# A change to a kernel

A Trainium2 kernel in Tile for eight cores. Each change is traced through the code before it is run; then its result is given, and at the end why.

## The inputs

From the reference program:

~~~python
D_MODEL = 2048
BATCH = 1
SEQ = 256
DEPTH = 2
CHUNK = 64
N_META = 16
N_A_LAYERS = DEPTH // 2
N_B_LAYERS = DEPTH - N_A_LAYERS
SSD_EXPAND = 2
SSD_D_INNER = SSD_EXPAND * D_MODEL
SSD_HEADDIM = 64
SSD_HEADS = SSD_D_INNER // SSD_HEADDIM
SSD_GROUPS = 8
SSD_HEADS_PER_GROUP = SSD_HEADS // SSD_GROUPS
SSD_STATE = 128
SSD_CONV = 4
SSD_CONV_DIM = SSD_D_INNER + 2 * SSD_GROUPS * SSD_STATE
SSD_IN_DIM = SSD_D_INNER + SSD_CONV_DIM + SSD_HEADS
SB_HEAD_DIM = 128
SB_HEADS = D_MODEL // SB_HEAD_DIM
SB_WIDTH = SB_HEADS * SB_HEAD_DIM
Q_BLOCK = 128
FFN_HIDDEN = -(-8 * D_MODEL // (3 * 256)) * 256
EPS = 1e-6
kernel_name = "yoco_ssd_stickbreaking_hybrid"
_drawn_inputs = setup_float32
def setup_float32(seed: int = 0) -> dict:
    key = jax.random.key(0)
    ks = jax.random.split(key, 24)
    f32 = jnp.float32
    def nrm(k, shape, scale):
        return jax.random.normal(k, shape, f32) * scale
    x = nrm(ks[0], (BATCH, SEQ, D_MODEL), 1.0)
    meta_tokens = nrm(ks[1], (N_META, D_MODEL), 1.0)
    norm_mix = 1.0 + nrm(ks[2], (DEPTH, D_MODEL), 0.02)
    norm_ffn = 1.0 + nrm(ks[3], (DEPTH, D_MODEL), 0.02)
    ssd_in_proj = nrm(ks[4], (N_A_LAYERS, D_MODEL, SSD_IN_DIM), D_MODEL ** -0.5)
    ssd_conv_w = nrm(ks[5], (N_A_LAYERS, SSD_CONV, SSD_CONV_DIM), SSD_CONV ** -0.5)
    ssd_conv_b = nrm(ks[6], (N_A_LAYERS, SSD_CONV_DIM), 0.02)
    dt0 = jnp.exp(jax.random.uniform(ks[7], (N_A_LAYERS, SSD_HEADS), f32,
                                     math.log(1e-3), math.log(1e-1)))
    ssd_dt_bias = dt0 + jnp.log(-jnp.expm1(-dt0))
    ssd_a_log = jnp.log(jax.random.uniform(ks[8], (N_A_LAYERS, SSD_HEADS), f32, 1.0, 16.0))
    ssd_d = 1.0 + nrm(ks[9], (N_A_LAYERS, SSD_HEADS), 0.02)
    ssd_norm = 1.0 + nrm(ks[10], (N_A_LAYERS, SSD_D_INNER), 0.02)
    ssd_out_proj = nrm(ks[11], (N_A_LAYERS, SSD_D_INNER, D_MODEL), SSD_D_INNER ** -0.5)
    kv_norm = 1.0 + nrm(ks[12], (D_MODEL,), 0.02)
    w_kv = nrm(ks[13], (D_MODEL, 2 * SB_WIDTH), D_MODEL ** -0.5)
    sb_w_q = nrm(ks[14], (N_B_LAYERS, D_MODEL, SB_WIDTH), D_MODEL ** -0.5)
    sb_w_o = nrm(ks[15], (N_B_LAYERS, SB_WIDTH, D_MODEL), SB_WIDTH ** -0.5)
    ffn_gate_up = nrm(ks[16], (DEPTH, D_MODEL, 2 * FFN_HIDDEN), D_MODEL ** -0.5)
    ffn_down = nrm(ks[17], (DEPTH, FFN_HIDDEN, D_MODEL), FFN_HIDDEN ** -0.5)
    final_norm = 1.0 + nrm(ks[18], (D_MODEL,), 0.02)
    return {"x": x, "meta_tokens": meta_tokens, "norm_mix": norm_mix, "norm_ffn": norm_ffn,
            "ssd_in_proj": ssd_in_proj, "ssd_conv_w": ssd_conv_w, "ssd_conv_b": ssd_conv_b,
            "ssd_dt_bias": ssd_dt_bias, "ssd_a_log": ssd_a_log, "ssd_d": ssd_d,
            "ssd_norm": ssd_norm, "ssd_out_proj": ssd_out_proj, "kv_norm": kv_norm,
            "w_kv": w_kv, "sb_w_q": sb_w_q, "sb_w_o": sb_w_o, "ffn_gate_up": ffn_gate_up,
            "ffn_down": ffn_down, "final_norm": final_norm}
def setup_float32(seed=0):
    import zlib
    import numpy as np
    out = dict(_drawn_inputs(seed))
    spreads = {}
    factors = {'norm_ffn': 3.654,
     'ssd_d': 4.469,
     'ssd_norm': 3.376,
     'kv_norm': 19.421,
     'final_norm': 8.083}
    for name, (base, spread) in spreads.items():
        noise = np.random.default_rng([zlib.crc32(name.encode()), seed]).standard_normal(out[name].shape)
        drawn = base * np.exp(spread * noise) if base else spread * noise
        out[name] = __import__('jax').numpy.asarray(drawn.astype(out[name].dtype))
    for name, factor in factors.items():
        out[name] = (out[name] * factor).astype(out[name].dtype)
    return out
def setup_inputs():
    return {k: jnp.asarray(v).astype(jnp.bfloat16) for k, v in setup_float32(0).items()}
~~~

## The kernel

This version passes the check below. Parts that the changes do not touch are left out, as marked.

~~~python
from contextlib import ExitStack
import ml_dtypes
import numpy as np
import concourse.bass as bass
from concourse import mybir
BF = mybir.dt.bfloat16
FH = mybir.dt.float16
F32 = mybir.dt.float32
AF = mybir.ActivationFunctionType
ALU = mybir.AluOpType
AX = ("core_a", "core_b", "hbm")
GROUPS = [list(range(8))]
EPS = 1e-6
L = 272
HALVES = ((0, 144), (144, 128))
CHUNKS = ((0, 16), (16, 128), (144, 128))
def input_shard_spec():
    return {
        "norm_ffn": (None, AX),
                "final_norm": (AX,),
        "ssd_norm": (None, AX),
        "ssd_d": (None, AX),
        "ssd_dt_bias": (None, AX),
        "ssd_a_log": (None, AX),
        "ssd_out_proj": (None, None, AX),
        "sb_w_q": (None, None, AX),
        "sb_w_o": (None, None, AX),
        "ffn_down": (None, None, AX),
    }
def const_table():
    i = np.arange(128)
    r, c = i[:, None], i[None, :]
    mats = [
        (r == c),
        (r <= c),
        (r > c),
        -(r >= c).astype(np.float32),
        (r < c),
        np.where(r >= c, -1e30, 0.0),
        np.full((128, 128), 1.0 / 2048.0),
        np.full((128, 128), -1.0),
        np.full((128, 128), 1.0),
    ]
    return np.concatenate([np.asarray(m, np.float32) for m in mats], axis=1).astype(
        ml_dtypes.bfloat16
    )
def kernel(tc, ins, outs):
    nc = tc.nc
    with ExitStack() as es:
        es.enter_context(tc.manual_schedule(engines={getattr(mybir.EngineType, e) for e in ("PE", "SP", "Activation", "DVE", "Pool")}))
        _body(tc, nc, ins, outs[0], es)
def _body(tc, nc, ins, out, es):
    V, S, P, T, SP = nc.vector, nc.scalar, nc.gpsimd, nc.tensor, nc.sync
    wp = es.enter_context(tc.sbuf_pool(name="wp", bufs=1))
    cp = es.enter_context(tc.sbuf_pool(name="cp", bufs=1))
    ap_ = es.enter_context(tc.sbuf_pool(name="act", bufs=1))
    pm = es.enter_context(tc.psum_pool(name="pm", bufs=4))
    pq = es.enter_context(tc.psum_pool(name="pq", bufs=4))
    early = ExitStack()
    tp = early.enter_context(tc.sbuf_pool(name="early", bufs=1))
    front = ExitStack()
    fp = front.enter_context(tc.sbuf_pool(name="front", bufs=1, side="right"))
    def acc():
        return pm.tile([128, 512], F32, name="ps_mm", tag="mm")
    def sm():
        return pq.tile([128, 512], F32, name="ps_sm", tag="sm")
    epst = cp.tile([128, 1], F32, name="epst")
    V.memset(epst[:], EPS)
    def ln_set():
        S.preload_act_table_set("natural_log_exp_and_others")
    def tanh_set():
        S.preload_act_table_set("exp_and_others")
    def rsqrt(dst, src, scale=1.0):
        S.activation(dst, src, AF.Ln, bias=epst[0 : dst.shape[0], :], scale=scale)
        S.activation(dst, dst, AF.Exp, scale=-0.5)
    def dep(later, earlier):
        tc.add_manual_dep(
            later.ins, earlier.ins.name,
            mybir.DependencyInfo(mybir.DependencyClass.Sync, mybir.DependencyReason.DATA),
            reason="weight pacing",
        )
    hist = []
    def wload(dst, src, pace=3):
        d = SP.dma_start(out=dst, in_=src)
        if pace and len(hist) >= pace:
            dep(d, hist[-pace])
        hist.append(d)
    blk = {}
    def open_block(outs, n):
        close_block()
        st = ExitStack()
        cc = st.enter_context(tc.collective(replica_groups=GROUPS, shared_outs=outs, sems=n))
        blk.update(st=st, cc=cc, k=0)
    def close_block():
        if blk.get("st"):
            blk["st"].close()
            blk["st"] = None
    def send(items):
        cc, k0 = blk["cc"], blk["k"]
        blk["k"] += len(items)
        incs = []
        for k, (d, s_, dims) in enumerate(items):
            f, r = dims.split(" ", 1)
            pat = f"R {dims} -> S {f} R {r}" if f != "1" else f"R p {r} -> S (R p) {r}"
            incs.append(cc.remote_dma_broadcast_einops(d, s_, remote_sem=cc.sems[k0 + k], repeat=pat))
        for k, (d, _, _) in enumerate(items):
            cc.wait_inc(cc.sems[k0 + k], incs[k], acquire=[d])
    xin = wp.tile([128, 3, 2048], BF, name="xin", tag="wgu1")
    xm, xt = xin[0:16, 2, :], xin[:, 0:2, :]
    SP.dma_start(out=xt[:, 0, :], in_=ins["x"][0, 0:128, :])
    SP.dma_start(out=xt[:, 1, :], in_=ins["x"][0, 128:256, :])
    SP.dma_start(out=xm, in_=ins["meta_tokens"][:, :])
    pid = SP.partition_id()
    gpid = P.partition_id()
    warm = fp.tile([128, 512], BF, name="warm", tag="pre")
    V.memset(warm[:], 0.0)
    pw = sm()
    for _ in range(14):
        T.matmul(pw[:], warm[:, 0:128], warm[:], start=True, stop=True)
    ln_set()
    ctab = nc.inline_tensor(const_table(), name="consts")
    ctv = ctab[:, :].rearrange("p (a f) -> p a f", f=128)
    cst = cp.tile([128, 9, 128], BF, name="cst")
    S.dma_start(out=cst[:, 0, :], in_=ctv[:, 0, :])
    IDN, TRI, U, NL, SU, NEG, MEAN, NONE, ONES = (cst[:, i, :] for i in range(9))
    stk = cp.tile([24, 128], BF, name="stk")
    stm = cp.tile([16, 128], BF, name="stm")
    stl = cp.tile([80, 128], BF, name="stl")
    def rows(ap):
        return ap.rearrange("(a p) -> a p", p=128)
    cw, cb = ins["ssd_conv_w"], ins["ssd_conv_b"]
    S.dma_start(out=stm[:], in_=rows(ins["norm_mix"][0, :]))
    for k in range(4):
        P.dma_start(out=stk[4 * k : 4 + 4 * k, :], in_=rows(cw[0, k, bass.ds(gpid * 512, 512)]))
    P.dma_start(out=stk[16:20, :], in_=cw[0, :, bass.ds(gpid * 128 + 4096, 128)])
    P.dma_start(out=stk[20:24, :], in_=cw[0, :, bass.ds(gpid * 128 + 5120, 128)])
    dtb = cp.tile([128, 8], BF, name="dtb")
    alog = cp.tile([128, 8], BF, name="alog")
    dsk = cp.tile([128, 4], BF, name="dsk")
    dv = ins["ssd_d"][0:1, :].rearrange("o (i h) -> o h i", h=2)
    with nc.allow_non_contiguous_dma(reason="8 head scalars"):
        P.dma_start(out=dsk[0:64, :], in_=dv[:, 0, :].to_broadcast([64, 4]))
        P.dma_start(out=dsk[64:128, :], in_=dv[:, 1, :].to_broadcast([64, 4]))
    cbr = cp.tile([1, 6, 128], BF, name="cbr")
    P.dma_start(
        out=cbr[:, 0:4, :], in_=cb[0:1, bass.ds(gpid * 512, 512)].rearrange("o (a p) -> o a p", p=128)
    )
    P.dma_start(out=cbr[:, 4, :], in_=cb[0:1, bass.ds(gpid * 128 + 4096, 128)])
    P.dma_start(out=cbr[:, 5, :], in_=cb[0:1, bass.ds(gpid * 128 + 5120, 128)])
    xo = fp.tile([128, 2, 256], BF, name="xo")
    xom = fp.tile([16, 256], BF, name="xom")
    P.dma_start(
        out=xo[:], in_=ins["x"][0, :, bass.ds(gpid * 256, 256)].rearrange("(t p) c -> p t c", p=128)
    )
    P.dma_start(out=xom[:], in_=ins["meta_tokens"][:, bass.ds(gpid * 256, 256)])
    gfin = cp.tile([128, 256], BF, name="gfin")
    P.dma_start(out=gfin[:], in_=ins["final_norm"][:].unsqueeze(0).to_broadcast([128, 256]))
    ip = ins["ssd_in_proj"][0].rearrange("(k p) c -> p k c", p=128)
    w_bc = wp.tile([128, 16, 264], BF, name="w_bc", tag="wbc")
    w_x = wp.tile([128, 16, 512], BF, name="w_x", tag="wx")
    w_z = wp.tile([128, 16, 512], BF, name="w_z", tag="wz")
    for q in range(4):
        ks = slice(4 * q, 4 * q + 4)
        wload(w_x[:, ks, :], ip[:, ks, bass.ds(pid * 512 + 4096, 512)], 0)
        if q == 1:
            SP.dma_start(out=w_bc[:, :, 256:264], in_=ip[:, :, bass.ds(pid * 8 + 10240, 8)])
            SP.dma_start(out=dtb[:], in_=ins["ssd_dt_bias"][0:1, :].to_broadcast([128, 8]))
            SP.dma_start(out=alog[:], in_=ins["ssd_a_log"][0:1, :].to_broadcast([128, 8]))
            SP.dma_start(out=cst[:, 1:9, :], in_=ctv[:, 1:9, :])
    for q in range(2):
        ks = slice(8 * q, 8 * q + 8)
        wload(w_bc[:, ks, 0:128], ip[:, ks, bass.ds(pid * 128 + 8192, 128)], 0)
    for q in range(2):
        ks = slice(8 * q, 8 * q + 8)
        wload(w_bc[:, ks, 128:256], ip[:, ks, bass.ds(pid * 128 + 9216, 128)], 0)
    for q in range(4):
        ks = slice(4 * q, 4 * q + 4)
        wload(w_z[:, ks, :], ip[:, ks, bass.ds(pid * 512, 512)], 0)
    SP.dma_start(out=stl[0:4, :], in_=ins["norm_ffn"][:, :].rearrange("l (a p) -> (l a) p", p=128))
    SP.dma_start(out=stl[4:8, :], in_=rows(ins["ssd_norm"][0, :]))
    SP.dma_start(out=stl[32:48, :], in_=rows(ins["kv_norm"][:]))
    SP.dma_start(out=stl[64:80, :], in_=rows(ins["norm_mix"][1, :]))
    w_out = wp.tile([128, 8, 4, 256], BF, name="w_out")
    wo_ = ins["ssd_out_proj"][0].rearrange("(r i p) c -> p r i c", i=4, p=128)
    for q in range(4):
        rs = slice(2 * q, 2 * q + 2)
        wload(w_out[:, rs], wo_[:, rs], 3)
    GC = ((0, 256), (256, 448))
    def load_gu(layer, gi):
        src = ins["ffn_gate_up"][layer].rearrange("(k p) c -> p k c", p=128)
        c0, cn = GC[gi]
        w = wp.tile([128, 16, 2, cn], BF, name=f"w_gu{layer}{gi}", tag=f"wgu{gi}")
        nq = 2 + 2 * gi
        for q in range(nq):
            ks = slice(16 // nq * q, 16 // nq * (q + 1))
            wload(w[:, ks, 0, :], src[:, ks, bass.ds(pid * 704 + c0, cn)])
            wload(w[:, ks, 1, :], src[:, ks, bass.ds(pid * 704 + 5632 + c0, cn)])
        return w
    def load_dn(layer, gate=None, gate3=None):
        w = dp.tile([128, 8, 6, 256], BF, name=f"w_dn{layer}", tag="wdn", bufs=1)
        src = ins["ffn_down"][layer].rearrange("(r f) c -> f r c", f=704)
        for i in range(5):
            wload(w[:, :, i, :], src[i * 128 : i * 128 + 128])
            if i == 0 and gate is not None:
                dep(hist[-1], gate)
            if i == 3 and gate3 is not None:
                dep(hist[-1], gate3)
        wload(w[0:64, :, 5, :], src[640:704])
        return w
    idf = cp.tile([128, 128], F32, name="idf")
    idh = cp.tile([128, 128], FH, name="idh")
    onef = cp.tile([8, 128], F32, name="onef")
    V.memset(onef[:], 1.0 / 2048.0)
    onr = cp.tile([1, 144], FH, name="onr")
    V.memset(onr[:], 1.0)
    gv = cp.tile([128, 80], F32, name="gv")
    gssd = cp.tile([128, 4], F32, name="gssd")
    dgd = tp.tile([128, 4, 128], BF, name="dgd")
    dskf = cp.tile([128, 4], F32, name="dskf")
    aneg = cp.tile([128, 8], F32, name="aneg")
    ss0 = cp.tile([128, 3, 2], F32, name="ss0")
    V.memset(ss0[:], 1.0)
    junk = fp.tile([128, 2048], BF, name="junk", tag="dgc")
    def square_v(dst, src, jk):
        V.scalar_tensor_tensor(jk, src, 1.0, src, op0=ALU.mult, op1=ALU.mult, accum_out=dst)
    def square_s(dst, src, jk):
        S.activation(jk, src, AF.Square, accum_out=dst)
    SQ = 1408
    r0 = cp.tile([128, 3], F32, name="r0")
    xn, xnm = xt.bitcast(FH), xm.bitcast(FH)
    def sq_row(dst, src, n):
        square_s(dst[:, 0:1], src[:, 0:SQ], junk[0:n, 0:SQ])
        square_v(dst[:, 1:2], src[:, SQ:], junk[0:n, SQ:])
    def norm_row(j, src, dst, n):
        sq_row(ss0[0:n, j, :], src, n)
        V.tensor_tensor(r0[0:n, j : j + 1], ss0[0:n, j, 0:1], ss0[0:n, j, 1:2], op=ALU.add)
        rsqrt(r0[0:n, j : j + 1], r0[0:n, j : j + 1], 1.0 / 2048.0)
        V.tensor_scalar(dst, src, r0[0:n, j : j + 1], None, op0=ALU.mult)
    uT = [fp.tile([128, 16, n], FH, name=f"uT{h}") for h, (t0, n) in enumerate(HALVES)]
    gc = cp.tile([128, 40], F32, name="gc")
    def transpose_in(src, m, dst):
        per = min(8, 1024 // m)
        for b in range(16 // per):
            pt = pq.tile([128, 1024], FH, name="pt", tag="sm")
            for k in range(per):
                kt = b * per + k
                T.transpose(pt[:, k * m : k * m + m], src[:, kt * 128 : kt * 128 + 128], idh[0:m, 0:m])
            if b == 0:
                V.tensor_tensor(
                    dst[:, b * per : b * per + per, :], pt[:, 0 : per * m].rearrange("p (k t) -> p k t", t=m),
                    gc[:, b * per : b * per + per].unsqueeze(2).to_broadcast([128, per, m]), op=ALU.mult,
                )
            else:
                for k in range(per):
                    kt = b * per + k
                    S.activation(dst[:, kt, :], pt[:, k * m : k * m + m], AF.Copy, scale=gc[:, kt : kt + 1])
    norm_row(1, xt[:, 0, :], xn[:, 0, :], 128)
    V.tensor_copy(idh[:], IDN)
    pst = pq.tile([128, 1024], BF, name="pst", tag="sm")
    T.transpose(pst[:, 0:16], stm[:], IDN[0:16, 0:16])
    V.tensor_copy(gc[:, 0:16], pst[:, 0:16])
    norm_row(2, xt[:, 1, :], xn[:, 1, :], 128)
    transpose_in(xn[:, 0, :], 128, uT[0][:, :, 16:144])
    norm_row(0, xm, xnm, 16)
    transpose_in(xn[:, 1, :], 128, uT[1][:])
    transpose_in(xnm, 16, uT[0][:, :, 0:16])
    w_gu0 = [load_gu(0, 0), load_gu(0, 1)]
    pre = fp.tile([128, 6, L + 3], FH, name="pre", tag="pre")
    V.memset(pre[:, :, 0:3], 0.0)
    dt8 = cp.tile([128, 3, 8], F32, name="dt8")
    dA = cp.tile([128, 3, 8], FH, name="dA")
    dtv = cp.tile([128, 3, 8], F32, name="dtv")
    dab = cp.tile([128, 3, 8], F32, name="dab")
    S.activation(aneg[:], alog[:], AF.Exp)
    V.tensor_scalar(aneg[:], aneg[:], -1.0, None, op0=ALU.mult)
    pd = sm()
    for j, (h, t0) in enumerate(((0, 0), (0, 16), (1, 0))):
        for kt in range(16):
            T.matmul(
                pd[:, 8 * j : 8 * j + 8], uT[h][:, kt, t0 : t0 + 128], w_bc[:, kt, 256:264],
                start=(kt == 0), stop=(kt == 15),
            )
    def b3(ap):
        return ap.unsqueeze(1).to_broadcast([128, 3, 8])
    V.tensor_tensor(dtv[:], pd[:, 0:24].rearrange("p (j h) -> p j h", h=8), b3(dtb[:]), op=ALU.add)
    S.activation(dab[:], dtv[:], AF.Abs)
    S.activation(dab[:], dab[:], AF.Exp, scale=-1.0)
    S.activation(dab[:], dab[:], AF.Ln, bias=1.0)
    V.scalar_tensor_tensor(dtv[:], dtv[:], 0.0, dab[:], op0=ALU.max, op1=ALU.add)
    V.tensor_scalar(dt8[:], dtv[:], 0.125, None, op0=ALU.mult)
    V.tensor_tensor(dA[:], dtv[:], b3(aneg[:]), op=ALU.mult)
    dgc = fp.tile([128, 4, 6, 128], BF, name="dgc", tag="dgc")
    pst = pq.tile([128, 1024], BF, name="pst3", tag="sm")
    T.transpose(pst[:, 0:24], stk[:], IDN[0:24, 0:24])
    V.tensor_copy(gc[:, 16:40], pst[:, 0:24])
    for i in (0, 1, 2, 3, 4, 5):
        for k in range(4):
            o = 16 + 4 * k + i if i < 4 else 32 + 4 * (i - 4) + k
            V.tensor_scalar(dgc[:, k, i, :], IDN, gc[:, o : o + 1], None, op0=ALU.mult)
    def bc_heads(ap, n, w):
        return ap.unsqueeze(2).to_broadcast([n, 8, w])
    dax, vv, dec, e1, e2 = {}, {}, {}, {}, {}
    el = None
    def prep(j):
        t0, n = CHUNKS[j]
        dax[j] = fp.tile([128, 8, 64], FH, name=f"dax{j}", tag="dax", bufs=2)
        V.tensor_copy(dax[j][0:n], bc_heads(dA[0:n, j, :], n, 64))
        vv[j] = fp.tile([128, 8, n], FH, name=f"vv{j}", tag="vv" if j else "vv0", bufs=1)
        P.tensor_tensor(
            vv[j][0:n], bc_heads(dA[0:n, j, :], n, n),
            TRI[0:n, 0:n].unsqueeze(1).to_broadcast([n, 8, n]), op=ALU.mult,
        )
    prep(0)
    prep(1)
    def decays(j):
        t0, n = CHUNKS[j]
        daxf = dax[j][:].rearrange("p h d -> p (h d)")
        if j > 0:
            pe = sm()
            for i in range(4):
                T.matmul(
                    pe[:, i * n : i * n + n], daxf[0:n, i * 128 : i * 128 + 128], TRI[0:n, 0:n],
                    start=True, stop=True,
                )
            e1[j] = tp.tile([128, 4, n], FH, name=f"e1{j}")
            S.activation(e1[j][:], pe[:, 0 : 4 * n].rearrange("p (i q) -> p i q", q=n), AF.Exp)
        if j < 2:
            p2 = sm()
            T.matmul(p2[0:n, 0:8], U[0:n, 0:n], dA[0:n, j, :], start=True, stop=True)
            e2[j] = tp.tile([128, 8], F32, name=f"e2{j}")
            S.activation(e2[j][0:n, :], p2[0:n, 0:8], AF.Exp)
        dec[j] = tp.tile([128, 8, n], FH, name=f"dec{j}")
        for hh in range(2):
            pseg = sm()
            hs = slice(4 * hh, 4 * hh + 4)
            pv = pseg[0:n, 0 : 4 * n].rearrange("p (h q) -> p h q", q=n)
            T.matmul(pv, U[0:n, 0:n], vv[j][0:n, hs, :], start=True, stop=True)
            S.activation(dec[j][0:n, hs, :], pv, AF.Exp)
        if j == 1:
            nonlocal el
            pl = sm()
            T.matmul(pl[:, 0:512], ONES[0:n, :], daxf[0:n, :], start=True, stop=True)
            el = tp.tile([128, 512], FH, name="el")
            S.activation(el[:], pl[:, 0:512], AF.Exp)
    act = [tp.tile([128, 6, n], FH, name=f"act{h}") for h, (t0, n) in enumerate(HALVES)]
    zg = [tp.tile([128, 4, n], FH, name=f"zg{h}") for h, (t0, n) in enumerate(HALVES)]
    def in_tile(i, h):
        t0, n = HALVES[h]
        ps = acc()
        for kt in range(16):
            w = (
                w_x[:, kt, i * 128 : i * 128 + 128]
                if i < 4
                else w_bc[:, kt, (i - 4) * 128 : (i - 4) * 128 + 128]
            )
            T.matmul(ps[:, 0:n], w, uT[h][:, kt, :], start=(kt == 0), stop=(kt == 15))
        if i % 2:
            S.copy(pre[:, i, 3 + t0 : 3 + t0 + n], ps[:, 0:n])
        else:
            V.tensor_copy(pre[:, i, 3 + t0 : 3 + t0 + n], ps[:, 0:n])
    def silu2(dst, src, n):
        th = fp.tile([128, 144], F32, name="th", bufs=2)
        S.activation(th[:, 0:n], src, AF.Tanh, scale=0.5)
        V.scalar_tensor_tensor(dst, th[:, 0:n], 1.0, src, op0=ALU.add, op1=ALU.mult)
    def conv(i, h):
        t0, n = HALVES[h]
        pc = sm()
        T.matmul(pc[:, 0:n], cbr[:, i, :], onr[:, 0:n], start=True, stop=False)
        for k in range(4):
            T.matmul(
                pc[:, 0:n], dgc[:, k, i, :], pre[:, i, t0 + k : t0 + k + n], start=False, stop=(k == 3)
            )
        silu2(act[h][:, i, :], pc[:, 0:n], n)
    def z_tile(i, h):
        z_act(i, h, z_mm(i, h))
    def z_act(i, h, ps):
        n = HALVES[h][1]
        silu2(zg[h][:, i, :], ps[:, 0:n], n)
    def z_mm(i, h):
        t0, n = HALVES[h]
        ps = acc()
        for kt in range(16):
            T.matmul(
                ps[:, 0:n], w_z[:, kt, i * 128 : i * 128 + 128], uT[h][:, kt, :],
                start=(kt == 0), stop=(kt == 15),
            )
        return ps
    mine_g = [ap_.tile([128, 4, n], FH, name=f"mg{h}", tag=f"mg{h}") for h, (t0, n) in enumerate(HALVES)]
    recv_g = [ap_.tile([128, 8, 4, n], FH, name=f"rg{h}", tag=f"rg{h}") for h, (t0, n) in enumerate(HALVES)]
    xd, bt, Sst, gt = {}, {}, {}, {}
    for h in range(2):
        gt[h] = tp.tile([128, 4, HALVES[h][1]], F32, name=f"gt{h}")
    def ssd_in(j):
        t0, n = CHUNKS[j]
        h = 0 if j < 2 else 1
        sl = slice(t0 - HALVES[h][0], t0 - HALVES[h][0] + n)
        px = pq.tile([128, 1024], FH, name="px", tag="sm")
        for i in range(4):
            T.transpose(px[0:n, i * 128 : i * 128 + 128], act[h][:, i, sl], idh[:])
        if j < 2:
            T.transpose(px[0:n, 512:640], act[h][:, 4, sl], idh[:])
        pcb = sm()
        T.matmul(pcb[0:n, 0:n], act[h][:, 4, sl], act[h][:, 5, sl], start=True, stop=True)
        cbm = tp.tile([128, 128], FH, name="cbm", bufs=1)
        V.tensor_tensor(cbm[0:n, 0:n], pcb[0:n, 0:n], TRI[0:n, 0:n], op=ALU.mult)
        xd[j] = tp.tile([128, 8, 64], FH, name=f"xd{j}", tag=f"xd{j % 2}")
        V.tensor_tensor(
            xd[j][0:n], px[0:n, 0:512].rearrange("p (h d) -> p h d", d=64),
            bc_heads(dt8[0:n, j, :], n, 64), op=ALU.mult,
        )
        V.tensor_tensor(
            dec[j][0:n], dec[j][0:n],
            cbm[0:n, 0:n].unsqueeze(1).to_broadcast([n, 8, n]), op=ALU.mult,
        )
        if j < 2:
            bt[j] = tp.tile([128, 128], FH, name=f"bt{j}")
            S.copy(bt[j][0:n, :], px[0:n, 512:640])
    def ssd_y(j):
        t0, n = CHUNKS[j]
        h = 0 if j < 2 else 1
        sl = slice(t0 - HALVES[h][0], t0 - HALVES[h][0] + n)
        py = acc()
        for i in range(4):
            T.matmul(
                py[:, i * n : i * n + n], dgd[:, i, :], act[h][:, i, sl],
                start=(i == 0), stop=False, skip_group_check=True,
            )
        if j > 0:
            pof = sm()
            for i in range(4):
                T.matmul(
                    pof[:, i * n : i * n + n], Sst[j - 1][:, i * 128 : i * 128 + 128], act[h][:, 5, sl],
                    start=True, stop=True,
                )
        for hd in range(8):
            po = (hd % 2) * 64
            T.matmul(
                py[po : po + 64, (hd // 2) * n : (hd // 2) * n + n], xd[j][0:n, hd, :], dec[j][0:n, hd, :],
                start=False, stop=True, skip_group_check=True,
            )
        pyv = py[:, 0 : 4 * n].rearrange("p (i q) -> p i q", q=n)
        g_ = gt[h][:, :, sl]
        if j > 0:
            V.tensor_tensor(g_, e1[j][:], pof[:, 0 : 4 * n].rearrange("p (i q) -> p i q", q=n), op=ALU.mult)
            V.tensor_tensor(g_, g_, pyv, op=ALU.add)
            return lambda: V.tensor_tensor(g_, g_, zg[h][:, :, sl], op=ALU.mult)
        return lambda: V.tensor_tensor(g_, pyv, zg[h][:, :, sl], op=ALU.mult)
    def ssd_state(j):
        t0, n = CHUNKS[j]
        xe = tp.tile([128, 8, 64], FH, name="xe", tag="xe", bufs=1)
        P.tensor_tensor(xe[0:n], xd[j][0:n], bc_heads(e2[j][0:n, :], n, 64), op=ALU.mult)
        ps = sm()
        T.matmul(ps[:, 0:512], bt[j][0:n, :], xe[0:n].rearrange("p h d -> p (h d)"), start=True, stop=True)
        Sst[j] = tp.tile([128, 512], FH, name=f"Sst{j}")
        if j == 0:
            V.tensor_copy(Sst[j][:], ps[:, 0:512])
        else:
            P.tensor_tensor(el[:], el[:], Sst[0][:], op=ALU.mult)
            V.tensor_tensor(Sst[j][:], el[:], ps[:, 0:512], op=ALU.add)
    sqg = {}
    def gate_sq(h):
        ln_set()
        sqg[h] = tp.tile([128, 4, 144], BF, name="sq", tag="sq", bufs=1)
        S.activation(sqg[h][:, :, 0 : HALVES[h][1]], gt[h][:], AF.Square)
    def gate_send(h):
        n = HALVES[h][1]
        pn = sm()
        for i in range(4):
            T.matmul(pn[:, 0:n], MEAN, sqg[h][:, i, 0:n], start=(i == 0), stop=(i == 3))
        rg = tp.tile([128, 144], F32, name="rgn", bufs=1)
        rsqrt(rg[:, 0:n], pn[:, 0:n])
        tanh_set()
        for i in range(4):
            V.scalar_tensor_tensor(
                mine_g[h][:, i, :], gt[h][:, i, :], gssd[:, i : i + 1], rg[:, 0:n],
                op0=ALU.mult, op1=ALU.mult,
            )
        send([(recv_g[h][:], mine_g[h][:], "p i c")])
    def stream_tiles(name, ns, sstag):
        rh = [ap_.tile([128, 8, 2, n], BF, name=f"{name}{h}", tag=f"h0{h}") for h, n in enumerate(ns)]
        rs = [ap_.tile([8, n], F32, name=f"{name}ss{h}", tag=f"ss{sstag}{h}") for h, n in enumerate(ns)]
        return rh, rs
    rh1, rs1 = stream_tiles("h1", (144, 128), 1)
    open_block([t[:] for t in recv_g + rh1 + rs1], 6)
    in_tile(0, 0)
    in_tile(1, 0)
    in_tile(2, 0)
    decays(0)
    in_tile(3, 0)
    decays(1)
    prep(2)
    in_tile(0, 1)
    decays(2)
    tanh_set()
    pst = pq.tile([128, 1024], BF, name="pst2", tag="sm")
    for b in range(3):
        m = (8, 16, 16)[b]
        T.transpose(pst[:, 32 * b : 32 * b + m], stl[32 * b : 32 * b + m, :], IDN[32 * b : 32 * b + m, 32 * b : 32 * b + m])
        V.tensor_copy(gv[:, 32 * b : 32 * b + m], pst[:, 32 * b : 32 * b + m])
    V.tensor_scalar(gssd[:], gv[:, 4:8], 0.5, None, op0=ALU.mult)
    V.tensor_copy(idf[:], IDN)
    V.tensor_scalar(dskf[:], dsk[:], 0.5, None, op0=ALU.mult)
    for i in range(4):
        V.tensor_scalar(dgd[:, i, :], IDN, dskf[:, i : i + 1], None, op0=ALU.mult)
    hres = cp.tile([128, 2, L], F32, name="hres", tag="he")
    for a in range(2):
        pt = pq.tile([128, 1024], BF, name="pt", tag="sm")
        cs = slice(a * 128, a * 128 + 128)
        T.transpose(pt[:, 0:16], xom[:, cs], IDN[0:16, 0:16])
        T.transpose(pt[:, 16:144], xo[:, 0, cs], IDN)
        T.transpose(pt[:, 144:272], xo[:, 1, cs], IDN)
        V.tensor_copy(hres[:, a, :], pt[:, 0:L])
    in_tile(4, 0)
    conv(0, 0)
    in_tile(5, 0)
    for i in (1, 2, 3, 4):
        conv(i, 0)
    conv(5, 0)
    in_tile(1, 1)
    ssd_in(0)
    ssd_in(1)
    in_tile(2, 1)
    in_tile(3, 1)
    ssd_state(0)
    for i in range(4):
        z_tile(i, 0)
    ssd_y(0)()
    ssd_y(1)()
    in_tile(4, 1)
    conv(0, 1)
    in_tile(5, 1)
    gate_sq(0)
    ssd_state(1)
    gate_send(0)
    for i in (1, 2, 3, 4, 5):
        conv(i, 1)
    z_tile(0, 1)
    z_tile(1, 1)
    ssd_in(2)
    z_tile(2, 1)
    ps = z_mm(3, 1)
    g1 = ssd_y(2)
# ... lines 543 to 545 left out
    front.close()
    dp = es.enter_context(tc.sbuf_pool(name="dn", bufs=1, side="right", reuse_waits="tile"))
    def finish_half(ps2, hf, hin, hout, n, g, rh, rs, scale):
        sq = ap_.tile([128, 2, 144], BF, name="sqh", tag="sqh")
        mh = ap_.tile([128, 2, n], BF, name="mh", tag=f"mh{hf}")
        for a in range(2):
            V.scalar_tensor_tensor(hout[:, a, :], ps2[a], scale, hin[:, a, :], op0=ALU.mult, op1=ALU.add)
            if g is None:
                V.tensor_copy(mh[:, a, :], hout[:, a, :])
            else:
                V.tensor_scalar(mh[:, a, :], hout[:, a, :], gv[:, g + a : g + a + 1], None, op0=ALU.mult)
        send([(rh[hf][:], mh[:], "p a c")])
        P.tensor_tensor(sq[:, :, 0:n], hout, hout, op=ALU.mult)
        def tail():
            pn = sm()
            for a in range(2):
                T.matmul(pn[0:1, 0:n], ONES[:, 0:1], sq[:, a, 0:n], start=(a == 0), stop=(a == 1))
            ms = ap_.tile([1, n], F32, name="ms", tag=f"ms{hf}")
            V.tensor_copy(ms[:], pn[0:1, 0:n])
            send([(rs[hf][:], ms[:], "1 c")])
        return tail
    def row_scale(rs, n, tanh=True):
        pn = sm()
        T.matmul(pn[:, 0:n], onef[:], rs[:], start=True, stop=True)
        R = lt.tile([128, n], F32, name="R", tag="R")
        ln_set()
        rsqrt(R[:], pn[:, 0:n])
        if tanh:
            tanh_set()
        return R
    w_kv = wp.tile([128, 16, 2, 256], BF, name="w_kv", tag="wx")
    wk = ins["w_kv"].rearrange("(k p) c -> p k c", p=128)
    for q in range(2):
        ks = slice(8 * q, 8 * q + 8)
        for s_ in range(2):
            wload(w_kv[:, ks, s_, :], wk[:, ks, bass.ds(pid * 256 + s_ * 2048, 256)])
    class Ffn:
        def __init__(self, layer, w, rh, rs, ns):
            self.layer, self.w, self.rh, self.rs, self.ns = layer, w, rh, rs, ns
            self.wm = wp.tile([128, 16, 2, 64], BF, name=f"w_mix{layer}", tag="wbc")
            self.r3 = [ap_.tile([128, 8, 3, n], FH, name=f"r3{layer}{h}", tag=f"rg{h}") for h, n in enumerate(ns)]
            self.r2 = [ap_.tile([128, 8, 2, n], FH, name=f"r2{layer}{h}", tag=f"r2{h}") for h, n in enumerate(ns)]
            self.r1 = [ap_.tile([64, 8, n], FH, name=f"r1{layer}{h}", tag=f"r1{h}") for h, n in enumerate(ns)]
            self.m3 = [lt.tile([128, 3, n], FH, name="m3", tag=f"m3{h}", bufs=1) for h, n in enumerate(ns)]
            self.m2 = [lt.tile([128, 2, n], FH, name="m2", tag=f"m2{h}", bufs=1) for h, n in enumerate(ns)]
            self.m1 = [lt.tile([64, n], FH, name="m1", tag=f"m1{h}", bufs=1) for h, n in enumerate(ns)]
        def mix(self):
            for s_ in range(2):
                V.tensor_copy(self.wm[:, :, s_, :], self.w[1][:, :, s_, 384:448])
        def unit(self, hf, i):
            n = self.ns[hf]
            ps = acc()
            if i == 5:
# ... lines 599 to 603 left out
                R = self.R
                g_, u_, m, R1, R2 = ps[0:64, 0:n], ps[64:128, 0:n], 64, R[0:64, :], R[64:128, :]
                dst = self.m1[hf][:]
            else:
# ... lines 608 to 616 left out
                R = self.R
                g_, u_, m, R1, R2 = ps[:, 0:n], ps[:, n : 2 * n], 128, R[:], R[:]
                dst = self.m3[hf][:, i, :] if i < 3 else self.m2[hf][:, i - 3, :]
            gr = lt.tile([128, 144], F32, name="gr")
            ur = lt.tile([128, 144], F32, name="ur")
            th = lt.tile([128, 144], F32, name="thf")
# ... lines 623 to 627 left out
        def send3(self, hf):
            send([(self.r3[hf][:], self.m3[hf][:], "p i c")])
        def send2(self, hf):
            send([(self.r1[hf][:], self.m1[hf][:], "p c"), (self.r2[hf][:], self.m2[hf][:], "p i c")])
        def kpairs(self, hf):
            for r in range(8):
                for i in range(3):
                    yield r, i, 128, self.r3[hf][:, r, i, :]
            for r in range(8):
                yield r, 5, 64, self.r1[hf][:, r, :]
            for r in range(8):
                for i in range(2):
                    yield r, 3 + i, 128, self.r2[hf][:, r, i, :]
    h1 = cp.tile([128, 2, L], F32, name="h1", tag="ho")
    def out_proj(hf, between=None):
        t0, n = HALVES[hf]
        p2 = []
# ... lines 645 to 658 left out
    early.close()
    lt = es.enter_context(tc.sbuf_pool(name="late", bufs=2, reuse_waits="tile"))
    tail = out_proj(1)
    f0 = Ffn(0, w_gu0, rh1, rs1, (144, 128))
# ... lines 663 to 670 left out
    w_qo = wp.tile([128, 2, 16, 256], BF, name="w_qo", tag="wz")
# ... lines 672 to 682 left out
    h2 = cp.tile([128, 2, L], F32, name="h2", tag="he")
    rh2, rs2 = stream_tiles("h2", (144, 128), 2)
    def down0(hf):
        t0, n = HALVES[hf]
        ps = acc()
# ... lines 688 to 698 left out
    mine_o = [ap_.tile([128, 2, 128], FH, name=f"mo{h}", tag=f"mg{h}") for h in range(2)]
    recv_o = [ap_.tile([128, 8, 2, 128], FH, name=f"ro{h}", tag=f"rg{h}") for h in range(2)]
    def scale_kv(k0, k1):
        for kt in range(k0, k1):
            V.tensor_scalar(w_kv[:, kt].bitcast(FH), w_kv[:, kt], gv[:, 32 + kt : 33 + kt], None, op0=ALU.mult)
    def scale_q(k0, k1):
        for kt in range(k0, k1):
            S.activation(w_qo[:, 0, kt].bitcast(FH), w_qo[:, 0, kt], AF.Copy, scale=gv[:, 64 + kt : 65 + kt])
# ... lines 707 to 726 left out
    kT = lt.tile([128, 2, L], FH, name="kT", bufs=1)
    vT = lt.tile([128, 2, L], FH, name="vT", bufs=1)
    qT = lt.tile([128, 2, 256], FH, name="qT", bufs=1)
    vt = lt.tile([128, 3, 256], FH, name="vt", bufs=1)
    Rk = {}
    def kq(hf):
        t0, n = HALVES[hf]
        sl = slice(t0, t0 + n)
        q0 = 16 if hf == 0 else 0
        for hd in range(2):
# ... lines 737 to 743 left out
            if hd == 0:
                R = Rk[hf] = row_scale(rs2[hf], n, False)
# ... lines 746 to 758 left out
    def vproj(hf):
        t0, n = HALVES[hf]
        R = Rk[hf]
# ... lines 762 to 771 left out
    def v_tok(hf):
        for j in ((0, 1), (2,))[hf]:
            t0, n = CHUNKS[j]
            pv = pq.tile([128, 1024], FH, name="pv", tag="sm")
            for hd in range(2):
                T.transpose(pv[0:n, hd * 128 : hd * 128 + 128], vT[:, hd, t0 : t0 + n], idh[:])
            V.tensor_copy(vt[0:n, j, :], pv[0:n, 0:256])
    sp, att = {}, {}
    def att_z(hf):
# ... lines 781 to 783 left out
        tiles = list(range(hf + 2))
        for j in tiles:
# ... lines 786 to 792 left out
            ab[j] = lt.tile([128, 256], F32, name="aab", tag=f"aab{j}", bufs=1)
# ... lines 794 to 796 left out
            s_ = lt.tile([128, 2, 128], FH, name="spt", tag=f"sp{j}{hf}", bufs=1)
# ... lines 798 to 806 left out
    def att_e(hf):
        qs = slice(hf * 128, hf * 128 + 128)
        tiles = list(range(hf + 2))
        for j in reversed(tiles):
# ... lines 811 to 822 left out
            a_ = lt.tile([128, 2, 128], FH, name="att", tag=f"att{j}", bufs=1)
            S.activation(a_[0:n].rearrange("p h q -> p (h q)"), pE[0:n, 0:256], AF.Exp)
            att[j] = a_
    def att_o(hf):
        tiles = list(range(hf + 2))
        po = acc()
        for hd in range(2):
            for j in reversed(tiles):
                n = CHUNKS[j][1]
                T.matmul(
                    po[:, hd * 128 : hd * 128 + 128], vt[0:n, j, hd * 128 : hd * 128 + 128],
                    att[j][0:n, hd, :], start=(j == tiles[-1]), stop=(j == 0),
                )
        V.tensor_copy(mine_o[hf][:].rearrange("p h q -> p (h q)"), po[:, 0:256])
        send([(recv_o[hf][:], mine_o[hf][:], "p h c")])
    h3 = cp.tile([128, 2, 256], F32, name="h3", tag="ho")
# ... lines 839 to 884 left out
    recv_f = [ap_.tile([128, 8, 129], F32, name=f"rf{h}", tag=f"h0{h}") for h in range(2)]
    open_block([f1.r3[1][:], recv_f[0][:], f1.r1[1][:], f1.r2[1][:]], 4)
    h3t = cp.tile([128, 2, 256], F32, name="h3t", tag="he")
    for t in range(2):
        pt = sm()
# ... lines 890 to 892 left out
    def down1(hf):
        ps = acc()
        ks = list(f1.kpairs(hf))
        for kk, (r, i, m, src) in enumerate(ks):
            T.matmul(ps[:, 0:256], src, w_dn1[0:m, r, i, :], start=(kk == 0), stop=(kk == len(ks) - 1))
        h4 = lt.tile([128, 256], F32, name="h4", bufs=1)
        V.scalar_tensor_tensor(h4[:], ps[:, 0:256], 0.5, h3t[:, hf, :], op0=ALU.mult, op1=ALU.add)
        mf = ap_.tile([128, 129], F32, name=f"mf{hf}", tag=f"mh{hf}")
        jk = lt.tile([128, 256], BF, name="jk", bufs=1)
        S.activation(jk[:], h4[:], AF.Square, accum_out=mf[:, 128:129])
        V.tensor_tensor(mf[:, 0:128].bitcast(BF), h4[:], gfin[:], op=ALU.mult)
        send([(recv_f[hf][:], mf[:], "p c")])
    def final(hf):
        st = lt.tile([128, 1], F32, name="st")
# ... lines 907 to 911 left out
        fo = ap_.tile([128, 8, 256], BF, name="fo", tag=f"rg{hf}")
# ... lines 913 to 935 left out
~~~

## The check

Each version is built for the chip and then run in the instruction-level simulator with its race detector on. The run must end, and the outputs must be finite and agree with the reference within bounds. A version can fail by a data race, a semaphore race, a deadlock, NaN or inf, wrong values, a read of memory that it has not written, or a refusal by the build. The simulator fills memory that was never written with NaN and refuses most reads of bytes that still belong to an earlier tile. Tile gives a tile its slot at its first write; tiles of one tag take their slots in the order in which the code first writes them, while other ready work may be reordered; a deadlock over slots is found when the kernel is built.

## Change 1, to the kernel above

~~~diff
--- before.py
+++ after.py
@@ -40,6 +40,7 @@
         np.full((128, 128), 1.0 / 2048.0),
         np.full((128, 128), -1.0),
         np.full((128, 128), 1.0),
+        (r // 8 == c // 8),
     ]
     return np.concatenate([np.asarray(m, np.float32) for m in mats], axis=1).astype(
         ml_dtypes.bfloat16
@@ -106,24 +107,26 @@
         for k, (d, _, _) in enumerate(items):
             cc.wait_inc(cc.sems[k0 + k], incs[k], acquire=[d])
     xin = wp.tile([128, 3, 2048], BF, name="xin", tag="wgu1")
-    xm, xt = xin[0:16, 2, :], xin[:, 0:2, :]
+    xm, xt = xin[:, 2, 0:256], xin[:, 0:2, :]
     SP.dma_start(out=xt[:, 0, :], in_=ins["x"][0, 0:128, :])
     SP.dma_start(out=xt[:, 1, :], in_=ins["x"][0, 128:256, :])
-    SP.dma_start(out=xm, in_=ins["meta_tokens"][:, :])
+    SP.dma_start(out=xm, in_=ins["meta_tokens"][:, :].rearrange("t (q c) -> (t q) c", q=8))
     pid = SP.partition_id()
     gpid = P.partition_id()
     warm = fp.tile([128, 512], BF, name="warm", tag="pre")
     V.memset(warm[:], 0.0)
-    pw = sm()
-    for _ in range(14):
-        T.matmul(pw[:], warm[:, 0:128], warm[:], start=True, stop=True)
+    pw = pm.tile([128, 512], F32, name="ps_w", tag="mm")
+    def warmup(k):
+        for _ in range(k):
+            T.matmul(pw[:], warm[:, 0:128], warm[:], start=True, stop=True)
+    warmup(13)
     ln_set()
     ctab = nc.inline_tensor(const_table(), name="consts")
     ctv = ctab[:, :].rearrange("p (a f) -> p a f", f=128)
-    cst = cp.tile([128, 9, 128], BF, name="cst")
-    S.dma_start(out=cst[:, 0, :], in_=ctv[:, 0, :])
-    IDN, TRI, U, NL, SU, NEG, MEAN, NONE, ONES = (cst[:, i, :] for i in range(9))
-    stk = cp.tile([24, 128], BF, name="stk")
+    cst = cp.tile([128, 10, 128], BF, name="cst")
+    S.dma_start(out=cst[:, 0:10:9, :], in_=ctv[:, 0:10:9, :])
+    IDN, TRI, U, NL, SU, NEG, MEAN, NONE, ONES, BLK = (cst[:, i, :] for i in range(10))
+    stk = cp.tile([30, 128], BF, name="stk")
     stm = cp.tile([16, 128], BF, name="stm")
     stl = cp.tile([80, 128], BF, name="stl")
     def rows(ap):
@@ -134,6 +137,9 @@
         P.dma_start(out=stk[4 * k : 4 + 4 * k, :], in_=rows(cw[0, k, bass.ds(gpid * 512, 512)]))
     P.dma_start(out=stk[16:20, :], in_=cw[0, :, bass.ds(gpid * 128 + 4096, 128)])
     P.dma_start(out=stk[20:24, :], in_=cw[0, :, bass.ds(gpid * 128 + 5120, 128)])
+    P.dma_start(out=stk[24:28, :], in_=rows(cb[0, bass.ds(gpid * 512, 512)]))
+    P.dma_start(out=stk[28:29, :], in_=cb[0:1, bass.ds(gpid * 128 + 4096, 128)])
+    P.dma_start(out=stk[29:30, :], in_=cb[0:1, bass.ds(gpid * 128 + 5120, 128)])
     dtb = cp.tile([128, 8], BF, name="dtb")
     alog = cp.tile([128, 8], BF, name="alog")
     dsk = cp.tile([128, 4], BF, name="dsk")
@@ -141,12 +147,6 @@
     with nc.allow_non_contiguous_dma(reason="8 head scalars"):
         P.dma_start(out=dsk[0:64, :], in_=dv[:, 0, :].to_broadcast([64, 4]))
         P.dma_start(out=dsk[64:128, :], in_=dv[:, 1, :].to_broadcast([64, 4]))
-    cbr = cp.tile([1, 6, 128], BF, name="cbr")
-    P.dma_start(
-        out=cbr[:, 0:4, :], in_=cb[0:1, bass.ds(gpid * 512, 512)].rearrange("o (a p) -> o a p", p=128)
-    )
-    P.dma_start(out=cbr[:, 4, :], in_=cb[0:1, bass.ds(gpid * 128 + 4096, 128)])
-    P.dma_start(out=cbr[:, 5, :], in_=cb[0:1, bass.ds(gpid * 128 + 5120, 128)])
     xo = fp.tile([128, 2, 256], BF, name="xo")
     xom = fp.tile([16, 256], BF, name="xom")
     P.dma_start(
@@ -211,8 +211,6 @@
     idh = cp.tile([128, 128], FH, name="idh")
     onef = cp.tile([8, 128], F32, name="onef")
     V.memset(onef[:], 1.0 / 2048.0)
-    onr = cp.tile([1, 144], FH, name="onr")
-    V.memset(onr[:], 1.0)
     gv = cp.tile([128, 80], F32, name="gv")
     gssd = cp.tile([128, 4], F32, name="gssd")
     dgd = tp.tile([128, 4, 128], BF, name="dgd")
@@ -220,7 +218,7 @@
     aneg = cp.tile([128, 8], F32, name="aneg")
     ss0 = cp.tile([128, 3, 2], F32, name="ss0")
     V.memset(ss0[:], 1.0)
-    junk = fp.tile([128, 2048], BF, name="junk", tag="dgc")
+    junk = fp.tile([128, 2048], BF, name="junk")
     def square_v(dst, src, jk):
         V.scalar_tensor_tensor(jk, src, 1.0, src, op0=ALU.mult, op1=ALU.mult, accum_out=dst)
     def square_s(dst, src, jk):
@@ -237,7 +235,7 @@
         rsqrt(r0[0:n, j : j + 1], r0[0:n, j : j + 1], 1.0 / 2048.0)
         V.tensor_scalar(dst, src, r0[0:n, j : j + 1], None, op0=ALU.mult)
     uT = [fp.tile([128, 16, n], FH, name=f"uT{h}") for h, (t0, n) in enumerate(HALVES)]
-    gc = cp.tile([128, 40], F32, name="gc")
+    gc = cp.tile([128, 46], F32, name="gc")
     def transpose_in(src, m, dst):
         per = min(8, 1024 // m)
         for b in range(16 // per):
@@ -261,9 +259,28 @@
     V.tensor_copy(gc[:, 0:16], pst[:, 0:16])
     norm_row(2, xt[:, 1, :], xn[:, 1, :], 128)
     transpose_in(xn[:, 0, :], 128, uT[0][:, :, 16:144])
-    norm_row(0, xm, xnm, 16)
+    warmup(3)
+    ssm = cp.tile([128, 1], F32, name="ssm")
+    square_s(ssm[:], xm, junk[:, 0:256])
+    V.tensor_copy(idf[:], IDN)
+    blkf = fp.tile([128, 128], F32, name="blkf", tag="xo")
+    V.tensor_copy(blkf[:], BLK)
+    pb = sm()
+    T.matmul(pb[:, 0:1], blkf[:], ssm[:], start=True, stop=True)
+    rm = cp.tile([128, 1], F32, name="rm")
+    rsqrt(rm[:], pb[:, 0:1], 1.0 / 2048.0)
+    V.tensor_scalar(xnm, xm, rm[:], None, op0=ALU.mult)
+    warmup(4)
     transpose_in(xn[:, 1, :], 128, uT[1][:])
-    transpose_in(xnm, 16, uT[0][:, :, 0:16])
+    pt = pq.tile([128, 1024], FH, name="pt", tag="sm")
+    for a in range(2):
+        T.transpose(pt[:, a * 128 : a * 128 + 128], xnm[:, a * 128 : a * 128 + 128], idh[:])
+    for a in range(2):
+        V.tensor_tensor(
+            uT[0][:, a:16:2, 0:16], pt[:, a * 128 : a * 128 + 128].rearrange("p (t q) -> p q t", q=8),
+            gc[:, a:16:2].unsqueeze(2).to_broadcast([128, 8, 16]), op=ALU.mult,
+        )
+    warmup(3)
     w_gu0 = [load_gu(0, 0), load_gu(0, 1)]
     pre = fp.tile([128, 6, L + 3], FH, name="pre", tag="pre")
     V.memset(pre[:, :, 0:3], 0.0)
@@ -289,14 +306,9 @@
     V.scalar_tensor_tensor(dtv[:], dtv[:], 0.0, dab[:], op0=ALU.max, op1=ALU.add)
     V.tensor_scalar(dt8[:], dtv[:], 0.125, None, op0=ALU.mult)
     V.tensor_tensor(dA[:], dtv[:], b3(aneg[:]), op=ALU.mult)
-    dgc = fp.tile([128, 4, 6, 128], BF, name="dgc", tag="dgc")
     pst = pq.tile([128, 1024], BF, name="pst3", tag="sm")
-    T.transpose(pst[:, 0:24], stk[:], IDN[0:24, 0:24])
-    V.tensor_copy(gc[:, 16:40], pst[:, 0:24])
-    for i in (0, 1, 2, 3, 4, 5):
-        for k in range(4):
-            o = 16 + 4 * k + i if i < 4 else 32 + 4 * (i - 4) + k
-            V.tensor_scalar(dgc[:, k, i, :], IDN, gc[:, o : o + 1], None, op0=ALU.mult)
+    T.transpose(pst[:, 0:30], stk[:], IDN[0:30, 0:30])
+    V.tensor_copy(gc[:, 16:46], pst[:, 0:30])
     def bc_heads(ap, n, w):
         return ap.unsqueeze(2).to_broadcast([n, 8, w])
     dax, vv, dec, e1, e2 = {}, {}, {}, {}, {}
@@ -344,6 +356,10 @@
             S.activation(el[:], pl[:, 0:512], AF.Exp)
     act = [tp.tile([128, 6, n], FH, name=f"act{h}") for h, (t0, n) in enumerate(HALVES)]
     zg = [tp.tile([128, 4, n], FH, name=f"zg{h}") for h, (t0, n) in enumerate(HALVES)]
+    cv = {}
+    def tap(i, k):
+        o = 16 + 4 * k + i if i < 4 else 32 + 4 * (i - 4) + k
+        return gc[:, o : o + 1]
     def in_tile(i, h):
         t0, n = HALVES[h]
         ps = acc()
@@ -354,23 +370,23 @@
                 else w_bc[:, kt, (i - 4) * 128 : (i - 4) * 128 + 128]
             )
             T.matmul(ps[:, 0:n], w, uT[h][:, kt, :], start=(kt == 0), stop=(kt == 15))
-        if i % 2:
-            S.copy(pre[:, i, 3 + t0 : 3 + t0 + n], ps[:, 0:n])
-        else:
-            V.tensor_copy(pre[:, i, 3 + t0 : 3 + t0 + n], ps[:, 0:n])
+        S.copy(pre[:, i, 3 + t0 : 3 + t0 + n], ps[:, 0:n])
+        cv[i, h] = fp.tile([128, 144], F32, name="cv", bufs=3)
+        S.activation(
+            cv[i, h][:, 0:n], ps[:, 0:n], AF.Identity, scale=tap(i, 3), bias=gc[:, 40 + i : 41 + i]
+        )
     def silu2(dst, src, n):
         th = fp.tile([128, 144], F32, name="th", bufs=2)
         S.activation(th[:, 0:n], src, AF.Tanh, scale=0.5)
         V.scalar_tensor_tensor(dst, th[:, 0:n], 1.0, src, op0=ALU.add, op1=ALU.mult)
     def conv(i, h):
         t0, n = HALVES[h]
-        pc = sm()
-        T.matmul(pc[:, 0:n], cbr[:, i, :], onr[:, 0:n], start=True, stop=False)
-        for k in range(4):
-            T.matmul(
-                pc[:, 0:n], dgc[:, k, i, :], pre[:, i, t0 + k : t0 + k + n], start=False, stop=(k == 3)
+        c = cv[i, h][:, 0:n]
+        for k in range(3):
+            V.scalar_tensor_tensor(
+                c, pre[:, i, t0 + k : t0 + k + n], tap(i, k), c, op0=ALU.mult, op1=ALU.add
             )
-        silu2(act[h][:, i, :], pc[:, 0:n], n)
+        silu2(act[h][:, i, :], c, n)
     def z_tile(i, h):
         z_act(i, h, z_mm(i, h))
     def z_act(i, h, ps):
@@ -489,16 +505,20 @@
     in_tile(3, 0)
     decays(1)
     prep(2)
-    in_tile(0, 1)
+    in_tile(4, 0)
     decays(2)
     tanh_set()
+    conv(0, 0)
+    conv(1, 0)
+    in_tile(5, 0)
+    conv(2, 0)
+    conv(3, 0)
     pst = pq.tile([128, 1024], BF, name="pst2", tag="sm")
     for b in range(3):
         m = (8, 16, 16)[b]
         T.transpose(pst[:, 32 * b : 32 * b + m], stl[32 * b : 32 * b + m, :], IDN[32 * b : 32 * b + m, 32 * b : 32 * b + m])
         V.tensor_copy(gv[:, 32 * b : 32 * b + m], pst[:, 32 * b : 32 * b + m])
     V.tensor_scalar(gssd[:], gv[:, 4:8], 0.5, None, op0=ALU.mult)
-    V.tensor_copy(idf[:], IDN)
     V.tensor_scalar(dskf[:], dsk[:], 0.5, None, op0=ALU.mult)
     for i in range(4):
         V.tensor_scalar(dgd[:, i, :], IDN, dskf[:, i : i + 1], None, op0=ALU.mult)
@@ -510,30 +530,32 @@
         T.transpose(pt[:, 16:144], xo[:, 0, cs], IDN)
         T.transpose(pt[:, 144:272], xo[:, 1, cs], IDN)
         V.tensor_copy(hres[:, a, :], pt[:, 0:L])
-    in_tile(4, 0)
-    conv(0, 0)
-    in_tile(5, 0)
-    for i in (1, 2, 3, 4):
-        conv(i, 0)
+    z_tile(0, 0)
+    conv(4, 0)
+    z_tile(1, 0)
     conv(5, 0)
-    in_tile(1, 1)
+    z_tile(2, 0)
+    z_tile(3, 0)
     ssd_in(0)
     ssd_in(1)
-    in_tile(2, 1)
-    in_tile(3, 1)
+    in_tile(4, 1)
+    in_tile(5, 1)
+    conv(4, 1)
     ssd_state(0)
-    for i in range(4):
-        z_tile(i, 0)
+    in_tile(0, 1)
+    conv(5, 1)
     ssd_y(0)()
     ssd_y(1)()
-    in_tile(4, 1)
+    in_tile(1, 1)
     conv(0, 1)
-    in_tile(5, 1)
     gate_sq(0)
     ssd_state(1)
+    in_tile(2, 1)
     gate_send(0)
-    for i in (1, 2, 3, 4, 5):
-        conv(i, 1)
+    conv(1, 1)
+    in_tile(3, 1)
+    conv(2, 1)
+    conv(3, 1)
     z_tile(0, 1)
     z_tile(1, 1)
     ssd_in(2)
~~~

### Trace

1. Hunks in order.
 a. `const_table` gains a tenth matrix, `r // 8 == c // 8`.
 b. `xm` becomes `xin[:, 2, 0:256]`, loaded by a rearranged DMA. `pw` moves from tag "sm" to "mm", and `warmup(k)` is reused later. `cst` grows to ten slices, and slices 0 and 9 arrive in one ACT DMA. `stk` grows to 30 rows.
 c. Three Pool DMAs put the conv bias in `stk[24:30]`. `cbr` and `onr` go.
 d. `junk` loses tag "dgc"; `gc` grows to 46 columns.
 e. The meta norm becomes 128-partition: `ssm`, `blkf` (tag "xo"), `pb`, `rm`, two transposes and strided writes to `uT[0]`.
 f. `dgc` is removed, and `stk` is transposed 30 wide.
 g. `cv` (front pool, `bufs=3`) is written in `in_tile`. `conv` becomes three DVE multiply-adds.
 h. The order of `in_tile`, `conv`, `z_tile` and the `ssd_*` calls changes, and the `idf` copy moves up.

2. Constants. `ctv` has 10 slices and `0:10:9` picks 0 and 9, matched on both sides. Slices 1 to 8 still come by `cst[:, 1:9, :]`. `IDN` and `BLK` therefore have a writer before `V.tensor_copy(blkf[:], BLK)`.

3. Meta layout. `"t (q c) -> (t q) c", q=8` gives 16*8 = 128 rows of 256, with partition p = 8t+q. `BLK` joins p//8, which is the token, so the f32 matmul `blkf.T @ ssm` gives each partition its token's full sum of squares. The scale 1/2048 sits in `rsqrt`. Transpose a puts channel 256q+128a+c on partition c, column 8t+q. The write `uT[0][:, a:16:2, 0:16]` has index kt = 2q+a: q=0, a=0 gives 0; q=3, a=1 gives 7; q=7, a=1 gives 15. Channel 128*kt+c matches, and `gc[:, a:16:2]` picks the same kt. The values are right.

4. `pw` and `warm`. `pw` holds one "mm" slot through the last `warmup(3)`, and no `acc()` is written before then. `warm` shares tag "pre" with `pre`, whose memset follows the last warmup, so that slot hands over cleanly. Each warmup matmul has `start=True`, and nobody reads `pw`.

5. Bias and taps. `stk` rows 24..27 hold the x bias, 28 the B bias and 29 the C bias. After the 30-wide transpose they are `gc[:, 40:46]`, and `40 + i` matches for i = 0..5. `tap(0,3)` = 28, `tap(3,3)` = 31, `tap(4,0)` = 32, `tap(5,3)` = 39: the old formula. All are written by `V.tensor_copy(gc[:, 16:46], ...)` before the first `in_tile`. Taps k=0..2 read `pre` at t0+k; tap 3 at t0+3 is the tile's own output, taken straight from PSUM. The sum equals the removed matmul chain, apart from rounding.

6. The tag of `blkf`. The line is `blkf = fp.tile([128, 128], F32, name="blkf", tag="xo")` in pool `fp`, which has `bufs=1`. Is another tile in tag "xo" alive? `xo = fp.tile([128, 2, 256], BF, name="xo")` gives no tag, so its tag is its name, "xo". Its first write is the early Pool DMA `P.dma_start(out=xo[:], in_=ins["x"]...)`, so `xo` takes the one slot first. Bytes are no issue: 1024 for `xo`, 512 for `blkf`.

7. When does `xo` end? Its readers are `T.transpose(pt[:, 16:144], xo[:, 0, cs], IDN)` and `T.transpose(pt[:, 144:272], xo[:, 1, cs], IDN)` in the `hres` loop, a=0 and a=1. That loop stands after `decays(2)`, `conv(3, 0)` and the `pst2` transposes. The slot is free only after the a=1 trip.

8. What waits on `blkf`? `V.tensor_copy(blkf[:], BLK)` needs the slot, and `T.matmul(pb[:, 0:1], blkf[:], ssm[:], ...)` needs that copy. Then `rsqrt(rm...)`, `xnm`, the meta transposes and `uT[0][:, :, 0:16]` need `pb`. On PE, the `pb` matmul stands ahead of the `xo` transposes. The cycle is: `blkf` copy waits for `xo` release, release waits for the PE transposes, and those stand behind the `pb` matmul, which waits for the `blkf` copy.

9. Could reordering break it by running the `xo` transposes early? Their outputs are `pt` tiles of tag "sm", and tiles of one tag are first written in code order. `pb = sm()` is an earlier "sm" tile, and its first write is the matmul that needs `blkf`. The `hres` `pt` cannot take its slot before `pb` takes one. The cycle therefore holds whether or not ready work is moved, and `manual_schedule` over all five engines leaves little room for moving it anyway.

10. `cv` with `bufs=3`. First writes are `in_tile` (0,0), (1,0), (2,0), which fill three slots. `in_tile(3, 0)` then needs a fourth: `cv[3,0]` is written by ACT and waits for `cv[0,0]`. Its last readers are in `conv(0, 0)`: the three DVE ops, the ACT `AF.Tanh` and the final DVE op of `silu2`. `conv(0, 0)` stands after `in_tile(3, 0)`, `decays(1)`, `prep(2)`, `in_tile(4, 0)`, `decays(2)` and `tanh_set()`. `manual_schedule` over all five engines keeps ScalarE in code order, so the `cv[3,0]` ACTIVATE blocks the Tanh that would free its slot. Five tiles would be live at `in_tile(4, 0)`. This is a second cycle.

11. Second half of `cv`: (4,1), (5,1), `conv(4, 1)`, (0,1), `conv(5, 1)`, (1,1), `conv(0, 1)`, and so on. At most two are live there, so three slots suffice.

12. Remaining places. `junk` alone is 4096 bytes and three `cv` slots are 1728, against the removed 6144-byte `dgc`; the front pool does not grow from these. `AF.Identity` runs in the log/exp set: the Trainium skill's ScalarE page lists identity among the fillers in every set. Its scale and bias are `[128, 1]` f32 pointers, which is legal. `conv` on DVE reads SBUF only, all starting at partition 0. `idf` is still written before any printed use. `ssd_in(0)` and `ssd_in(1)` follow `conv` 0..5 of half 0, and `ssd_y(0)` follows the four `z_tile(i, 0)` calls. `ssd_in(2)` follows all of half 1's convs.

13. Weighing. The arithmetic of the new meta norm and conv is sound. The slot cycle of steps 6 to 9 comes first: `blkf` asks for the single "xo" slot while `xo` is loaded and unread, and the readers of `xo` lie behind `blkf`'s own consumer on PE and in the "sm" tag order. Step 10 adds a likely second cycle. The forecast is a deadlock over slots, found when the kernel is built.

Verdict before the run: it deadlocks (chance of passing: 4 in 100).

### Result

The version deadlocked.

~~~text
concourse.bass_interp.DeadlockException: Deadlock detected!
Tile blkf_263 (needed by I-264, InstTensorCopy from kernel.py::267) is waiting for a slot of tag 'xo' of pool 'front' (bufs=1); all of that tag's slots are held by xo_164.
Tile w_gu01_315 (needed by I-316, InstDMACopy from kernel.py::85) is waiting for a slot of tag 'wgu1' of pool 'wp' (bufs=1); all of that tag's slots are held by xin_119.
If the tiles on a line above must be live at the same time, raise bufs= for their tag or give some of them another tag.
Core 0, ins I-266, InstMatmult from kernel.py::269 deadlocked waiting for instruction I-264, InstTensorCopy from kernel.py::267 to complete in instruction I-266
Core 0, ins I-268, InstActivation from kernel.py::75 deadlocked waiting for instruction I-266, InstMatmult from kernel.py::269 to complete in instruction I-268
Core 0, ins I-269, InstActivation from kernel.py::76 deadlocked waiting for instruction I-268, InstActivation from kernel.py::75 to complete in instruction I-269
Core 0, ins I-270, InstTensorScalarPtr from kernel.py::272 deadlocked waiting for instruction I-269, InstActivation from kernel.py::76 to complete in instruction I-270
Core 0, ins I-270, InstTensorScalarPtr from kernel.py::272 deadlocked waiting for instruction I-264, InstTensorCopy from kernel.py::267 to start in instruction I-270
Core 0, ins I-271, InstMatmult from kernel.py::121 deadlocked waiting for instruction I-266, InstMatmult from kernel.py::269 to start in instruction I-271
Core 0, ins I-272, InstMatmult from kernel.py::121 deadlocked waiting for instruction I-271, InstMatmult from kernel.py::121 to start in instruction I-272
Core 0, ins I-273, InstMatmult from kernel.py::121 deadlocked waiting for instruction I-272, InstMatmult from kernel.py::121 to start in instruction I-273
Core 0, ins I-276, InstMatmult from kernel.py::245 deadlocked waiting for instruction I-274, InstMatmult from /op
~~~

## Trying a fix

Steps 6 to 9 found it: blkf_263, needed by I-264, waits on tag 'xo' held by xo_164, and I-266 waits behind it. w_gu01 waiting on xin follows from that. blkf needs its own slot; the cycle of step 10 needs five cv slots. The message is cut.

~~~diff
--- before.py
+++ after.py
@@ -264,5 +264,5 @@
     square_s(ssm[:], xm, junk[:, 0:256])
     V.tensor_copy(idf[:], IDN)
-    blkf = fp.tile([128, 128], F32, name="blkf", tag="xo")
+    blkf = fp.tile([128, 128], F32, name="blkf")
     V.tensor_copy(blkf[:], BLK)
     pb = sm()
@@ -372,5 +372,5 @@
             T.matmul(ps[:, 0:n], w, uT[h][:, kt, :], start=(kt == 0), stop=(kt == 15))
         S.copy(pre[:, i, 3 + t0 : 3 + t0 + n], ps[:, 0:n])
-        cv[i, h] = fp.tile([128, 144], F32, name="cv", bufs=3)
+        cv[i, h] = fp.tile([128, 144], F32, name="cv", bufs=5)
         S.activation(
             cv[i, h][:, 0:n], ps[:, 0:n], AF.Identity, scale=tap(i, 3), bias=gc[:, 40 + i : 41 + i]
~~~

A slot of its own lets blkf be written while xo is unread. Five cv slots hold tiles 0 to 4, and conv(0, 0) precedes in_tile(5, 0). The front pool then grows by 1344 bytes per partition over the original, while dropping cbr and onr saves 1824 in cp against roughly 350 added, so space should hold. Left-out lines and a hidden numerical or ordering fault remain the risk. Chance of passing: 86 in 100.

The patched version passed the check.

The pass confirms that the two edits together cure the deadlock; the patched version was not run on a chip. Neither edit was run alone, so the need for five `cv` slots rests on counting, and no smaller number was tried. No order is added and no part of the change is given up; the cost is SBUF space, 512 bytes per partition for `blkf` and 1152 for two more `cv` slots.

## Why change 1 failed

The deciding rule is that a tile waits for a slot of its tag until a holder is released; it comes from the message and from the pool's `bufs=1`. The wait is a deadlock here because the last reads of `xo` stand on PE behind the `pb` matmul, which needs `blkf`. An untagged tile takes its name as its tag, so `xo` shared its slot with nothing before the change. For `cv` the same rule counts live tiles against `bufs`; before the change `conv` kept its sum in PSUM until `silu2`, and the only SBUF tile written in `in_tile` and read in `conv` was `pre`, a single tile for all columns that takes no new slot per call.

On a chip. The build stops while the instructions are being ordered, so no program exists and nothing reaches a chip.

The trace in hindsight. The forecast was right. Steps 6 to 8 decided it. The second fault of step 10 was not seen on its own: code order has five `cv` tiles live at `in_tile(4, 0)` and, after `conv(0, 0)` and `conv(1, 0)`, four at `in_tile(5, 0)`. The patched version has five slots, so it lacks that fault; `bufs=3` with the `blkf` fix is not run. The trace did not list the `w_gu01` wait on `xin`, which is likely a consequence, since the stalled normalization still needs `xin`. Step 9's reordering argument is not separately tested.

To carry over. When a new tile borrows a tag, count the holders of that tag against `bufs`, untagged tiles whose name is that tag included. Where the new tile must wait for a holder, check that no last use of that holder itself waits, by data, engine order or tag order, for the new tile's first write. When a change defers consumers, count the live tiles against `bufs`.
